# A change to a kernel

A Trainium2 kernel in raw Bass. Each change is traced through the code before it is run; then its result is given, and at the end why.

## The inputs

From the reference program:

~~~python
D_MODEL = 1024
BATCH = 1
SEQ = 512
DEPTH = 1
N_META = 16
BLOCK = 128
PAD = BLOCK - N_META
WINDOW = 128
A_HEADS = 8
A_KV_HEADS = 2
A_HEAD_DIM = 64
B_HEADS = 8
B_HEAD_DIM = 64
B_Q_RANK = 256
B_KV_RANK = 128
IDX_HEADS = 4
IDX_DIM = 64
TOPK_MAX = 256
N_BUCKETS = 32
MAX_DISTANCE = 128
TOTAL_HEADS = A_HEADS + B_HEADS
D_FF = -(-8 * D_MODEL // (3 * 256)) * 256
EPS = 1e-6
NEG = -1e30
IN_WIDTHS = (A_HEADS * A_HEAD_DIM, A_KV_HEADS * A_HEAD_DIM, A_KV_HEADS * A_HEAD_DIM,
             B_Q_RANK, B_KV_RANK, IDX_HEADS * IDX_DIM, IDX_DIM, IDX_HEADS, 2 * D_MODEL)
IN_SPLITS = tuple(sum(IN_WIDTHS[:i + 1]) for i in range(len(IN_WIDTHS) - 1))
D_IN = sum(IN_WIDTHS)
HEAD_DIM = 64
A_HEADS_2 = D_MODEL // 256
A_V_DIM = 2 * HEAD_DIM
A_WIDTH = A_HEADS_2 * A_V_DIM
B_HEADS_2 = D_MODEL // 128
B_KV_HEADS = max(1, B_HEADS_2 // 4)
B_GROUP = B_HEADS_2 // B_KV_HEADS
B_WIDTH = B_HEADS_2 * HEAD_DIM
D_FF_2 = -(-8 * D_MODEL // (3 * 256)) * 256
VA_W = A_WIDTH
def setup_inputs(seed=0):
    out = dict(first_inputs(seed))
    for name, value in second_inputs(seed + 1).items():
        if name != "x":
            out[name + "_2"] = value
    return out
def setup_inputs(seed=0):
    import zlib
    import numpy as np
    out = dict(_drawn_inputs(seed))
    spreads = {}
    factors = {'b_gates': 8.0,
     'q_norm_g': 8.0,
     'kv_norm_g': 4.826,
     'idx_k_ln_g': 3.27,
     'idx_k_ln_b': 5.704,
     'sinks': 8.0,
     'norm_mix_2': 3.536,
     'lambda_q1_2': 8.0,
     'lambda_k1_2': 3.091,
     'subln_gain_2': 6.679,
     'sink_logits_2': 64.0,
     'norm_ffn_2': 4.061,
     'norm_final_2': 8.052,
     'lambda_q2_2': 8.0,
     'lambda_k2_2': 8.0}
    for name, (base, spread) in spreads.items():
        noise = np.random.default_rng([zlib.crc32(name.encode()), seed]).standard_normal(out[name].shape)
        drawn = base * np.exp(spread * noise) if base else spread * noise
        out[name] = jnp.asarray(drawn.astype(out[name].dtype))
    for name, factor in factors.items():
        out[name] = (out[name] * factor).astype(out[name].dtype)
    return out
~~~

## The kernel

This version passes the check below. Parts that the changes do not touch are left out, as marked.

~~~python
from contextlib import ExitStack
import numpy as np
import concourse.bass as bass
from concourse import mybir
F32 = mybir.dt.float32
F32R = mybir.dt.float32r
BF16 = mybir.dt.bfloat16
I32 = mybir.dt.int32
ACT = mybir.ActivationFunctionType
ALU = mybir.AluOpType
AX_X = mybir.AxisListType.X
P = 128
D = 1024
KD = D // P
SEQ = 512
HT = SEQ // 2
NB = SEQ // P
META = 16
NKEY = META + SEQ
# ... lines 20 to 23 left out
NFH = max(FPARTS)
# ... lines 25 to 41 left out
HN_ROW = 576
# ... lines 43 to 80 left out
PAIR0, LOAD0, AFTER = {}, {}, {}
_pairs = _loads = 0
for _i, (_n, _s, _kc, _d) in enumerate(PHASES):
    PAIR0[_n], LOAD0[_n] = _pairs, _loads
# ... lines 85 to 90 left out
ROW = {}
NROWS = 0
# ... lines 93 to 97 left out
class Tally:
    def __init__(self, eng, sem):
        self.eng, self.sem, self.n, self.off = eng, sem, 0, 0
    def link(self, ins):
        ins.then_inc(self.sem, 1)
        self.n += 1
        self.eng.wait_ge(self.sem, self.off + self.n)
# ... lines 105 to 132 left out
def window2_units():
    for i in range(NB):
        lo, hi = max(i - 1, 0), min(i + 1, NB - 1)
# ... lines 136 to 167 left out
def build(nc, t, out):
    with ExitStack() as ctx:
        def sem(name):
            return ctx.enter_context(nc.semaphore(name))
# ... lines 172 to 181 left out
        hT = keep("hT", [P, KD, SEQ])
        stage = keep("stage", [P, 2, NFH * P])
        wh = keep("wh", [P, 2, NFH * P], F32R)
        wl = keep("wl", [P, 2, NFH * P], F32R)
        Rk = keep("Rk", [P, NKEY])
        R = Rk[:, META:NKEY]
# ... lines 188 to 190 left out
        gvec = keep("gvec", [P, NROWS])
# ... lines 192 to 205 left out
        Rmeta = keep("Rmeta", [P, 2, META])
# ... lines 207 to 228 left out
        hn = hn_rows[:, :, :, HN_ROW - NKEY:]
# ... lines 230 to 327 left out
        psS = ctx.enter_context(nc.psum_tensor("psS", [P, 4, 512], F32))
        def x_bank(k):
            return (psL[:, k % 2, :], psS[:, 2 + k % 2, :])[k // 2 % 2]
# ... lines 331 to 334 left out
        def kz_banks(c):
            return psT if c % 2 else psL
        def vB_bank(c):
            return (psL[:, 0, :], psL[:, 1, :], psT[:, 0, :], psT[:, 1, :], psL[:, 0, :])[c]
        psT = ctx.enter_context(nc.psum_tensor("psT", [P, 2, 512], F32))
        def fin_bank(n, half):
            return ((psS[:, 2, :], psS[:, 3, :]), (psL[:, 0, :], psL[:, 1, :]), (psS[:, 0, :], psS[:, 1, :]), (psT[:, 0, :], psS[:, 2, :]))[n][half]
        def last_bank(half, b):
            return (psS if half else psL)[:, b, 0:HT]
        fA_row = nc.dram_tensor("bias_row_A", [NH, LEN_A], F32).ap()
        fB_row = nc.dram_tensor("bias_row_B", [NH, LEN_B], F32).ap()
        fA_dram = nc.dram_tensor("bias_by_distance_A", [P, NH, LEN_A + 1], F32).ap()
        fB_dram = nc.dram_tensor("bias_by_distance_B", [P, NH, LEN_B + 1], F32).ap()
        w_in = [sem(f"w_in{b}") for b in range(2)]
        hi = [sem(f"hi{b}") for b in range(2)]
        lo = [sem(f"lo{b}") for b in range(2)]
        mm = [sem(f"mm{b}") for b in range(2)]
        ev = [sem(f"ev{b}") for b in range(2)]
        x_in = [sem(f"x_in{q}") for q in range(4)]
        dve_own = sem("dve_own")
# ... lines 355 to 362 stand in the diff
        nat_t, nat_taken, nat_ok, key_t, key_taken, bqhi, bqlo = [
            sem(n) for n in "nat_t nat_taken nat_ok key_t key_taken bqhi bqlo".split()]
        kz_mm, kz_even, kz_odd, vB_mm, vB_a, vB_d, cm8_ok, biasM_ok, vm8_ok = [
            sem(n) for n in "kz_mm kz_even kz_odd vB_mm vB_a vB_d cm8_ok biasM_ok vm8_ok".split()]
        lg_mm, lg_taken, lg_used = [sem(n) for n in "lg_mm lg_taken lg_used".split()]
        sel_ok, top_ok = sem("sel_ok"), sem("top_ok")
        th_ok = [sem(f"th_ok{b}") for b in range(2)]
        ph = {}
        for n in ("w1", "la", "df", "w2"):
            ph[n] = {k: sem(f"{n}_{k}") for k in "s neg p pt ptx pv meta es on".split()}
        oT_mm, o_hi, o_lo = [sem(n) for n in "oT_mm o_hi o_lo".split()]
        mix_ok, mix_hi, mix_lo, t_ok, hid_ok, hid_hi, hid_lo = [
            sem(n) for n in "mix_ok mix_hi mix_lo t_ok hid_ok hid_hi hid_lo".split()]
        h_sq, h_sq2, hg_hi, hg_lo = [sem(n) for n in "h_sq h_sq2 hg_hi hg_lo".split()]
        biasD_ok, biasW_ok, dist_ok, df_sum, y_sq, lam_e = [
            sem(n) for n in "biasD_ok biasW_ok dist_ok df_sum y_sq lam_e".split()]
        recip_ok, kbm_ok = sem("recip_ok"), sem("kbm_ok")
        hg_ok, xt_sum, xt_hi, xt_lo = [sem(n) for n in "hg_ok xt_sum xt_hi xt_lo".split()]
        ws_sum, ws_hi, ws_lo = [sem(n) for n in "ws_sum ws_hi ws_lo".split()]
        acc_x, acc_y, out_x, out_y, out_z, gate_ok = [sem(n) for n in "acc_x acc_y out_x out_y out_z gate_ok".split()]
        fin_gain, fin_rms, fin_out = sem("fin_gain"), sem("fin_rms"), sem("fin_out")
        last_mm, last_add, last_sq, last_sum_ok = sem("last_mm"), sem("last_add"), sem("last_sq"), sem("last_sum_ok")
        fin_t, fin_ok = [sem("fin_t0"), sem("fin_t1")], [sem("fin_ok0"), sem("fin_ok1")]
# ... lines 386 to 391 left out
        def _(sp):
            def load(name, i, b, src, col, piece=0, width=P):
                kc = KC[name]
                slot = stage[:, b, 0:kc * P].rearrange("p (k n) -> p k n", k=kc)
                if piece == 0 and not (name == "kv1" and isinstance(i, int) and i == 0):
                    sp.wait_ge(lo[b], PAIR0[name] + i)
# ... lines 398 to 400 left out
            for q in range(4):
                sp.dma_start(xin[:, :, q * XQ:(q + 1) * XQ], t["x"][0].rearrange("(n p) d -> p n d", p=P)[:, :, q * XQ:(q + 1) * XQ]).then_inc(x_in[q], 16)
                if q == 1:
                    load("kv1", 0, 0, win1, kv_cols[0])
# ... lines 405 to 407 left out
            load("kv1", 0, 1, win1, kv_cols[1])
# ... lines 409 to 411 left out
            for n in range(2, 4):
                load("kv1", 1, n % 2, win1, kv_cols[n])
# ... lines 414 to 470 left out
        def _(pool):
# ... lines 472 to 483 left out
            pool.memset(ones[:], 1.0).then_inc(consts, 1)
            pool.wait_ge(consts, 1)
# ... lines 486 to 488 left out
            pool.affine_select(out=causal[:], in_=causal[:], compare_op=ALU.is_ge, fill=NEG, base=NKEY - P,
                               pattern=[[-1, NKEY]], channel_multiplier=1).then_inc(zeros, 1)
# ... lines 491 to 500 left out
            def low(name, i, b):
                pool.wait_ge(hi[b], PAIR0[name] + i + 1)
                n = KC[name] * P
                pool.tensor_tensor(wl[:, b, 0:n], stage[:, b, 0:n], wh[:, b, 0:n].bitcast(F32), ALU.subtract).then_inc(lo[b], 1)
# ... lines 505 to 544 left out
            for b in range(2):
                pool.wait_ge(mm[b], PAIR0["br1"])
# ... lines 547 to 549 left out
            pool.wait_ge(ev[1], PAIR0["kv2"] + 1)
            pool.memset(m8d[:, :, 4 * META:], 0.0).then_inc(zeros, 1)
# ... lines 552 to 559 left out
            def stack_maps_meta(u):
# ... lines 561 to 564 left out
                pool.tensor_copy(m8d[:, i % 2, h * META:(h + 1) * META], W6[:, u % 3, 0, 0:META]).then_inc(ph["df"]["meta"], 1)
# ... lines 566 to 569 left out
            for b in range(2):
                pool.wait_ge(ev[b], PAIR0["kv2"] + 4)
            pool.tensor_copy(vm8[:, 0:4], vaT[:, :, 0:META].unsqueeze(2).broadcast_to([P, 4, NH, META])).then_inc(vm8_ok, 1)
            low_pair("qa2", 0)
            pool.wait_ge(ev[1], PAIR0["kv2"] + 5)
# ... lines 575 to 588 left out
            pool.wait_ge(zeros, 2)
# ... lines 590 to 597 left out
            for u in range(2, 16):
# ... lines 599 to 601 left out
                elif u < 4:
# ... lines 603 to 607 left out
        def _(act):
            act.preload_act_table(ACT.Exp)
            act.dma_start(rows[0:KD, :], t["attn_norm_g"].rearrange("a (k p) -> (a k) p", p=P)).then_inc(g1_in, 16)
            act.dma_start(metain[:, 0, :], t["meta_tokens"]).then_inc(meta_in, 16)
            act.dma_start(metain[:, 1, :], t["meta_tokens_2"]).then_inc(meta_in, 16)
            def high(name, i, b):
                act.wait_ge(w_in[b], 16 * (LOAD0[name] + LOADS[name]) + i * (16 * LOADS[name]))
                if not (name == "kv1" and isinstance(i, int) and i == 0):
                    act.wait_ge(mm[b], PAIR0[name] + i)
                n = KC[name] * P
                act.activation(wh[:, b, 0:n], stage[:, b, 0:n], ACT.Copy).then_inc(hi[b], 1)
            def high_next(name, i, last):
                if not last:
                    high(name, i + 1, 0)
                elif AFTER[name]:
                    high(AFTER[name], 0, 0)
            def only_high(name):
                if PAIRS[name] == 2:
                    high(name, 0, 1)
                    high_next(name, 0, False)
                elif PAIRS[name] > 2:
                    with act.Fori(0, PAIRS[name] - 1) as i:
                        high(name, i, 1)
# ... lines 631 to 649 stand in the diff
            for n in range(NB - 1):
# ... lines 651 to 657 stand in the diff
            act.activation(lam[:, 2:4], lam[:, 0:2], ACT.Exp).then_inc(lam_e, 1)
            only_high("bq1")
            high("iq1", 0, 1)
            act.wait_ge(ssq_in, 1)
            for k in range(2):
                g = ROW["q_norm_g"] + k
                act.activation(bqg[:, 0, k, :], bqT[:, k, :], ACT.Copy, scale=gvec[:, g:g + 1]).then_inc(bqhi, 1)
            for i in range(2):
                high("aq1", 0, i)
            high("aq1", 1, 0)
            high("aq1", 1, 1)
            act.wait_ge(key_t, 1)
            act.activation(cT[:, META:NKEY], psS[:, 0, :], ACT.Copy)
            act.activation(cT[:, 0:META], psT[:, 0, 0:META], ACT.Copy).then_inc(key_taken, 1)
            def relu_of(u0, u1):
                for u in range(u0, u1):
                    K = META + P * (u // 4 + 1)
# ... lines 675 to 683 left out
            high("uq1", 0, 0)
            relu_of(4, 8)
            high("uq1", 0, 1)
            relu_of(8, 9)
            high("uq1", 1, 0)
            relu_of(9, 10)
            high("uq1", 1, 1)
            high("gates1", 0, 0)
            relu_of(10, 13)
            high("gates1", 0, 1)
            relu_of(13, 16)
            def gate_high(l, j):
                for step in range(2 * KD):
                    if GATE_START[l][step] == j and (l == 2 or step):
                        if step % 2 == 0:
                            high(f"gates{l}", step // 2, 1)
                        else:
                            high_next(f"gates{l}", step // 2, step == 2 * KD - 1)
            def gate_tanh(l, j):
                for step in range(2 * KD):
                    if GATE_DONE[l][step] == j - 2:
                        i, b = divmod(step, 2)
                        act.wait_ge(ev[b], PAIR0[f"gates{l}"] + i + 1)
                        bias = bhalf[:, step:step + 1] if l == 1 else 0.0
                        act.activation(gate[:, step, :], tmp[:, b, :], ACT.Tanh, bias=bias, scale=0.5).then_inc(th_ok[b], 1)
            def mask_block(i):
                K = META + P * (i + 1)
                act.wait_ge(top_ok, i + 1)
                act.activation(selm[:, i, 0:K], acc[:, i, 0:K], ACT.Relu, bias=mask, scale=2.0 ** -27).then_inc(sel_ok, 1)
# ... lines 713 to 719 left out
            def take_turn(p, n, width, dst):
# ... lines 721 to 724 left out
                act.activation(dst[:, n % deep, 0:width], psT[:, n % 2, 0:width], ACT.Copy).then_inc(p["ptx"], 1)
            def heads_high(m, dst, gain=1.0, before={}):
                for i in range(NB):
# ... lines 728 to 730 left out
                    act.activation(dst[:, 0, :, i * P:(i + 1) * P], psS[:, i, :].rearrange("p (c q) -> p c q", c=4),
                                   ACT.Copy, scale=gain).then_inc(o_hi, 1)
# ... lines 733 to 746 left out
            def odd_keys(c):
                act.wait_ge(kz_mm, c + 1)
                act.activation(as_halves(kz[HD:P, c, :], NKEY), kz_banks(c)[HD:P, :, 0:NKEY // 2], ACT.Copy).then_inc(kz_odd, 1)
# ... lines 750 to 752 left out
            def values_odd(c):
                act.wait_ge(vB_mm, c + 1)
                act.activation(vB[:, c, :], vB_bank(c), ACT.Copy).then_inc(vB_a, 1)
# ... lines 756 to 767 left out
            def branches(l):
                name, m0 = f"br{l}", (l - 1) * KD
                def pair(i, last):
# ... lines 771 to 774 left out
                    act.activation(mix[:, 0, bass.ds(i, 1), :], mix32[:, 2, :], ACT.Copy).then_inc(mix_hi, 1)
# ... lines 776 to 779 left out
            def squares_and_gain(name, norm, grow):
                def chunk(i, b):
                    act.wait_ge(ev[b], PAIR0[name] + i + 1)
                    act.wait_ge(h_sq2, 2 * i + (squares_cleared(norm) + b))
                    act.activation(hn[:, 0, bass.ds(2 * i + b, 1), META:], hT[:, bass.ds(2 * i + b, 1), :], ACT.Copy,
                                   scale=gvec[:, bass.ds(2 * i + (grow + b), 1)]).then_inc(hg_hi, 1)
                    act.activation(sq[:], hT[:, bass.ds(2 * i + b, 1), :], ACT.Square).then_inc(h_sq, 1)
                    act.activation(hg[:, bass.ds(2 * i + b, 1), :], hT[:, bass.ds(2 * i + b, 1), :], ACT.Copy,
                                   scale=gvec[:, bass.ds(2 * i + (grow + b), 1)]).then_inc(hg_ok, 1)
# ... lines 789 to 796 left out
            def sum_high(pair, half):
# ... lines 798 to 801 left out
                act.activation(wsh[:, cols], wsum[:, cols], ACT.Copy).then_inc(ws_hi, 1)
            def second_high(name, i):
                act.wait_ge(w_in[1], 16 * (LOAD0[name] + LOADS[name]) + i * (16 * LOADS[name]))
                act.wait_ge(mm[1], PAIR0[name] + i)
                act.activation(wh[:, 1, SEQ:2 * SEQ], stage[:, 1, SEQ:2 * SEQ], ACT.Copy).then_inc(hi[1], 1)
            def token_sum_high(l, n):
                act.wait_ge(xt_sum, 4 * (l - 1) + n + 1)
                act.activation(xt[:, 0, TOKEN_SUMS[n]], (ta, tb)[n % 2][:], ACT.Copy).then_inc(xt_hi, 1)
            def inner_high(i, f0):
                act.wait_ge(hid_ok, f0 + i + 1)
                act.activation(hid[:, 0, i, :], ft[:, 4, :], ACT.Copy).then_inc(hid_hi, 1)
            def swiglu(l, part):
# ... lines 814 to 818 left out
                for i in range(plain):
                    if i:
                        high_next(name, i, False)
                    act.wait_ge(ev[0], PAIR0[name] + i + 1)
                    act.activation(ft[:, 1, :], ft[:, 0, :], ACT.Tanh, scale=0.5).then_inc(t_ok, 1)
# ... lines 824 to 840 left out
                for i, n in pairs_:
                    last = i == pairs_[-1][0]
                    act.wait_ge(acc_x, 3 * n + 1)
                    act.activation(part_x[:, 0:HT], psS[:, 0, 0:HT], ACT.Copy).then_inc(out_x, 1)
                    high(name, i + 1, 0)
                    act.wait_ge(mm[1], PAIR0[name] + i + 1)
                    act.activation(part_z[:, 0:HT], psS[:, 3, 0:HT], ACT.Copy).then_inc(out_z, 1)
                    act.wait_ge(acc_y, 2 * n + 1)
                    act.activation(part_z[:, HT:], psS[:, 2, 0:HT], ACT.Copy).then_inc(out_y, 1)
                    high(name, i + 1, 1)
                    act.wait_ge(acc_x, 3 * n + 2)
                    act.activation(part_x[:, HT:], psS[:, 0, 0:HT], ACT.Copy).then_inc(out_x, 1)
                    act.wait_ge(gate_ok, 2 * n + 1)
                    act.activation(ft[:, 1, :], ft[:, 0, :], ACT.Tanh, scale=0.5).then_inc(t_ok, 1)
                    act.wait_ge(gate_ok, 2 * n + 2)
                    act.activation(tanh2[:], ft[:, 2, :], ACT.Tanh, scale=0.5).then_inc(t_ok, 1)
# ... lines 857 to 874 left out
            def chunk1(i, b):
                act.wait_ge(ev[b], PAIR0[name] + i + 1)
                act.wait_ge(h_sq2, 2 * i + (squares_cleared(1) + b))
                n = bass.ds(2 * i + b, 1)
                act.activation(hn[:, 0, n, META:], hT[:, n, :], ACT.Copy, scale=g12[:, n]).then_inc(hg_hi, 1)
                act.activation(tmp[:, 0, :], hT[:, n, :], ACT.Square)
                act.activation(tmp[:, 1, :], hT[:, n, :], ACT.Square,
                               scale=gvec[:, bass.ds(2 * i + (ROW["final_norm_g"] + b), 1)]).then_inc(h_sq, 1)
# ... lines 883 to 888 left out
            act.wait_ge(mm[1], PAIR0[name])
            act.activation(hn[:, 0, :, 0:META], metaT[:, 1, :, :], ACT.Copy).then_inc(mhi, 1)
            for i in range(PAIRS[name]):
                pair1(i, i == PAIRS[name] - 1)
            def middle_meta():
                act.wait_ge(ev[0], PAIR0["kv2"] + PAIRS["kv2"])
                act.activation(kbm[:, 0:NEAR], kbz[:, META:META + NEAR], ACT.Copy)
                act.activation(kbm[:, NEAR:NEAR + META], kbz[:, 0:META], ACT.Copy)
                act.activation(kbm[:, NEAR + META:], kbz[:, META + NEAR:NKEY], ACT.Copy).then_inc(kbm_ok, 1)
# ... lines 898 to 935 left out
            def chunk2(i, b):
                act.wait_ge(ev[b], PAIR0[name] + i + 1)
                act.wait_ge(h_sq2, 2 * i + (squares_cleared(3) + b))
                act.activation(sq[:], hT[:, bass.ds(2 * i + b, 1), :], ACT.Square).then_inc(h_sq, 1)
                act.activation(hgf[:, bass.ds(2 * i + b, 1), :], hT[:, bass.ds(2 * i + b, 1), :], ACT.Copy,
                               scale=gvec[:, bass.ds(2 * i + (ROW["norm_final_2"] + b), 1)]).then_inc(fin_gain, 1)
# ... lines 942 to 955 left out
            def last_squares(half, b):
                act.wait_ge(last_add, 2 * half + b + 1)
                cols = slice(half * HT, (half + 1) * HT)
                act.activation(tmp[:, b, cols], hT[:, KD - 2 + b, cols], ACT.Square).then_inc(last_sq, 1)
            def last_gain(half, b):
                cols = slice(half * HT, (half + 1) * HT)
                g = ROW["norm_final_2"] + KD - 2 + b
                act.activation(hgf[:, KD - 2 + b, cols], hT[:, KD - 2 + b, cols], ACT.Copy, scale=gvec[:, g:g + 1]).then_inc(fin_gain, 1)
            def rows_out(n, half):
                act.wait_ge(fin_rms, n // 2 + 1)
                act.wait_ge(fin_t[half], n + 1)
                act.activation(yout[:, n, half * SEQ:(half + 1) * SEQ], fin_bank(n, half), ACT.Copy, scale=rs[:, n:n + 1]).then_inc(fin_ok[1], 1)
# ... lines 968 to 980 left out
        def _(v):
# ... lines 982 to 984 left out
            def low(name, i, b, by_pool=POOL_LOW):
                if name in by_pool:
                    return
                v.wait_ge(hi[b], PAIR0[name] + i + 1)
                n = KC[name] * P
                v.tensor_tensor(wl[:, b, 0:n], stage[:, b, 0:n], wh[:, b, 0:n].bitcast(F32), ALU.subtract).then_inc(lo[b], 1)
            def low_next(name, i, last):
                if not last:
                    low(name, i + 1, 0)
                elif AFTER[name]:
                    low(AFTER[name], 0, 0)
            def done(name, i, b):
                v.wait_ge(mm[b], PAIR0[name] + i + 1)
# ... lines 998 to 1003 left out
                step = rst[0:parts, 0:n]
                c = 3 / 8
                dv.link(v.tensor_scalar(y.bitcast(I32), x.bitcast(I32), -0.5, RSQRT_SEED, ALU.mult, ALU.add))
                dv.link(v.tensor_tensor(step, y, y, ALU.mult))
                dv.link(v.tensor_tensor(step, step, x, ALU.mult))
                dv.link(v.scalar_tensor_tensor(out=step, in0=step, scalar=-10 / 3, in1=step, op0=ALU.add, op1=ALU.mult))
                dv.link(v.scalar_tensor_tensor(out=y, in0=step, scalar=5.0, in1=y, op0=ALU.add, op1=ALU.mult))
                dv.link(v.scalar_tensor_tensor(out=step, in0=y, scalar=-0.5 * c ** 3, in1=y, op0=ALU.mult, op1=ALU.mult))
                dv.link(v.tensor_tensor(step, step, x, ALU.mult))
                ins = v.scalar_tensor_tensor(out=y, in0=step, scalar=1.5 * c, in1=y, op0=ALU.add, op1=ALU.mult)
                if done:
                    ins.then_inc(done[0], 1)
                    v.wait_ge(*done)
                else:
                    dv.link(ins)
            def diagonals(dst, r):
# ... lines 1020 to 1029 stand in the diff
            v.wait_ge(gvec_ok, 1)
            def meta_low(count):
                v.wait_ge(mhi, count)
                v.tensor_tensor(hn[:, 1, :, 0:META], metaT[:, count - 1, :, :], hn[:, 0, :, 0:META].bitcast(F32), ALU.subtract).then_inc(mlo, 1)
            def meta_squares(n):
                dv.link(v.tensor_tensor_reduce(out=squares[0:META, :], in0=metain[:, n, :], in1=metain[:, n, :], scale=1.0, scalar=0.0,
                                               op0=ALU.mult, op1=ALU.add, accum_out=st[0:META, 0, 4 + n:5 + n]))
            def meta_gain(l, name):
# ... lines 1038 to 1068 stand in the diff
            for n in range(2):
                v.tensor_scalar(meta_diag[:, n, :], ident[0:META, 0:META], rs[0:META, 4 + n:5 + n], None, ALU.mult)
            diagonals(diag, rs[:, 0:4]).then_inc(diag_ok, 1)
            low("kv1", 1, 0)
# ... lines 1073 to 1079 stand in the diff
                g = ROW["subln_gain_2"]
                dv.link(v.tensor_scalar(subg[:], gvec[:, g:g + 1], 1.0 - LAMBDA0, None, ALU.mult))
                g1, g2 = ROW["final_norm_g"], ROW["norm_mix_2"]
                dv.link(v.tensor_tensor(g12[:], gvec[:, g1:g1 + KD], gvec[:, g2:g2 + KD], ALU.mult))
                dv.link(v.tensor_scalar(bhalf[:], gvec[:, b0:b0 + 2 * KD], 0.5, None, ALU.mult))
                v.wait_ge(lam_in, 64)
                dv.link(v.tensor_tensor_reduce(out=lamj[:], in0=lam4[:, 0, :], in1=lam4[:, 1, :], scale=1.0, scalar=0.0,
                                               op0=ALU.mult, op1=ALU.add, accum_out=lam[:, 0:1]))
                dv.link(v.tensor_tensor_reduce(out=lamj[:], in0=lam4[:, 2, :], in1=lam4[:, 3, :], scale=1.0, scalar=0.0,
                                               op0=ALU.mult, op1=ALU.add, accum_out=lam[:, 1:2]))
                v.memset(lamj[:, 0:1], 0.0).then_inc(lam_sum, 1)
                v.wait_ge(f_mm, 1)
                v.tensor_copy(fA[:], psL[0:NH, 0, 0:LEN_A]).then_inc(fA_ok, 1)
                v.wait_ge(f_mm, 2)
                v.tensor_copy(fB[:, 0:512], psL[0:NH, 1, :])
                v.tensor_copy(fB[:, 512:LEN_B], psT[0:NH, 0, 0:LEN_B - 512]).then_inc(fA_ok, 1)
            def take_keys(name, i, b, dst):
                done(name, i, b)
                v.tensor_tensor(as_halves(dst, NKEY), psS[:, 2 * b:2 * b + 2, 0:NKEY // 2], as_halves(Rk[:], NKEY), ALU.mult).then_inc(ev[b], 1)
            def take_scaled(name, i, b, dst, by, scale=1.0):
                done(name, i, b)
                v.scalar_tensor_tensor(out=dst, in0=psL[:, b, :], scalar=scale, in1=by, op0=ALU.mult, op1=ALU.mult).then_inc(ev[b], 1)
            keys = [bkvT[:], ikwT[:], akz[:], avT[:]]
            for i in range(2):
                if i:
                    low("kv1", i, 1)
                take_keys("kv1", i, 0, keys[2 * i])
                if i:
                    low_next("kv1", i, True)
                take_keys("kv1", i, 1, keys[2 * i + 1])
# ... lines 1110 to 1112 left out
            take_scaled("bq1", 0, 0, bqT[:, 0, :], R)
            low("iq1", 0, 0, ())
            take_scaled("bq1", 0, 1, bqT[:, 1, :], R)
            low("iq1", 0, 1, ())
            v.wait_ge(ev[0], PAIR0["bq1"] + 1)
            v.wait_ge(ev[1], PAIR0["bq1"] + 1)
# ... lines 1119 to 1124 left out
            v.wait_ge(zeros, 1)
            v.wait_ge(nat_t, 1)
            for n, dst in enumerate((cn, ikn, avn)):
                dv.link(v.tensor_copy(dst[:, 0:NB, :], psS[:, n, :].rearrange("p (c f) -> p c f", c=NB)))
                ins = v.tensor_copy(dst[0:META, MC, :], psT[0:META, 0, n * P:(n + 1) * P])
# ... lines 1130 to 1189 left out
            v.wait_ge(bcast, 2)
            v.tensor_copy(sq[:], psT[:, 1, :]).then_inc(R_ok, 1)
            v.wait_ge(R_ok, 2)
# ... lines 1193 to 1203 left out
            def gate_part(l, j):
                for step in range(2 * KD):
                    if GATE_DONE[l][step] == j - 1:
# ... lines 1207 to 1210 left out
                        v.tensor_tensor(tmp[:, b, :], psL[:, b, :], R, ALU.mult).then_inc(ev[b], 1)
# ... lines 1212 to 1235 left out
            def heads_low(m, dst, gain=1.0, before=None):
                for i in range(NB):
# ... lines 1238 to 1241 left out
                    v.scalar_tensor_tensor(out=dst[:, 1, :, c], in0=psS[:, i, :].rearrange("p (c q) -> p c q", c=4), scalar=gain,
                                           in1=dst[:, 0, :, c].bitcast(F32), op0=ALU.mult, op1=ALU.subtract).then_inc(o_lo, 1)
# ... lines 1244 to 1277 left out
            def stack_meta(p, u, i, h, cols, dst):
# ... lines 1279 to 1281 left out
                v.tensor_copy(dst[:, i % 2, h * META:(h + 1) * META], cols).then_inc(p["meta"], 1)
            units = list(latent_units())
            p = ph["la"]
            for t in range(len(units) // 2 + 4):
                for u in (2 * t, 2 * t + 1) if 2 * t < len(units) else ():
# ... lines 1287 to 1289 left out
                    if u >= 4:
                        v.wait_ge(p["pt"], TURN[NH][u - 4] + 1)
                        v.wait_ge(p["meta"], u - 3)
# ... lines 1293 to 1309 left out
            def branches(l):
                name, m0 = f"br{l}", (l - 1) * KD
                def pair(i, last):
# ... lines 1313 to 1319 left out
                    for b in range(2):
                        v.wait_ge(ev[b], PAIR0[name] + i + 1)
# ... lines 1322 to 1335 left out
            def gain_low(n, count, gains, grow):
                v.wait_ge(hg_hi, count + 1)
                v.scalar_tensor_tensor(out=hn[:, 1, bass.ds(n, 1), META:], in0=hT[:, bass.ds(n, 1), :], scalar=gains[:, bass.ds(n + grow, 1)],
                                       in1=hn[:, 0, bass.ds(n, 1), META:].bitcast(F32), op0=ALU.mult, op1=ALU.subtract).then_inc(hg_lo, 1)
# ... lines 1340 to 1389 left out
            def second_low(name, i):
                v.wait_ge(hi[1], PAIR0[name] + i + 1)
                v.tensor_tensor(wl[:, 1, SEQ:2 * SEQ], stage[:, 1, SEQ:2 * SEQ], wh[:, 1, SEQ:2 * SEQ].bitcast(F32), ALU.subtract).then_inc(lo[1], 1)
# ... lines 1393 to 1395 left out
            def times_up(name, i, b, up, f0, gated, between=None):
                done(name, up, b)
                v.tensor_tensor(ft[:, 3, :], psL[:, b, :], R, ALU.mult).then_inc(ev[b], 1)
                if between:
                    between()
                v.wait_ge(ev[b], PAIR0[name] + up + 1)
# ... lines 1402 to 1405 left out
            def swiglu(l, part, head=None):
                name, f0, pairs_ = f"gu{l}{'abc'[part]}", before_part(l, part), gate_pairs(l, part)
                first, pair0 = pairs_[0]
                for i in range(first):
                    if i == 0:
# ... lines 1411 to 1415 left out
                        v.wait_ge(bcast, head[1])
                        v.tensor_copy(R, psT[:, 1, :]).then_inc(R_ok, 1)
                        v.wait_ge(R_ok, head[1])
# ... lines 1419 to 1425 left out
                    v.tensor_tensor(ft[:, 0, :], psL[:, 0, :], R, ALU.mult).then_inc(ev[0], 1)
# ... lines 1427 to 1443 left out
                for i, n in pairs_:
# ... lines 1445 to 1453 left out
                    v.tensor_tensor(ft[:, 0, :], ft[:, 0, :], R, ALU.mult).then_inc(gate_ok, 1)
# ... lines 1455 to 1459 left out
                    v.wait_ge(ev[1], PAIR0[name] + i + 1)
                    v.tensor_tensor(ft[:, 2, :], ft[:, 2, :], R, ALU.mult).then_inc(gate_ok, 1)
# ... lines 1462 to 1479 left out
            def add_down(name, i, b):
                done(name, i, b)
                n = bass.ds(2 * i + b, 1)
                v.tensor_tensor(hT[:, n, :], hT[:, n, :], psL[:, b, :], ALU.add).then_inc(ev[b], 1)
# ... lines 1484 to 1532 left out
            v.wait_ge(bcast, 4)
            v.tensor_copy(Rk[:, 0:META], Rmeta[:, 1, :])
            v.tensor_copy(R, psT[:, 1, :])
            v.tensor_copy(tmp[:, 1, :], psT[:, 0, :]).then_inc(R_ok, 1)
            v.wait_ge(R_ok, 4)
# ... lines 1538 to 1584 left out
            for j in range(16 + 5):
                if j == 2:
                    take_scaled("qb2", 1, 1, qbT[:, 3, :], R, QSCALE)
                if j < 16:
                    i, h = divmod(j, 4)
                    for m in range(2):
# ... lines 1591 to 1595 left out
                        if j >= 3 and m == 0:
                            v.wait_ge(p["pt"], TURN[4][j - 3] + 1)
                            v.wait_ge(p["meta"], j - 2)
# ... lines 1599 to 1620 left out
            for j in range(len(units) + 6):
                for u in (j, j + 1) if j < len(units) and j % 2 == 0 else ():
# ... lines 1623 to 1625 left out
                    if u >= 4:
                        v.wait_ge(p["pt"], TURN[NH][u - 4] + 1)
                        v.wait_ge(p["meta"], u - 3)
# ... lines 1629 to 1692 left out
            v.tensor_scalar(hgf[:, KD - 2, HT:], hT[:, KD - 2, HT:], gvec[:, g:g + 1], None, ALU.mult).then_inc(fin_gain, 1)
# ... lines 1694 to 1698 left out
        def _(pe):
            def product(name, i, b, x, meta=0, made=None, between={}):
                pe.wait_ge(lo[b], PAIR0[name] + i + 1)
                if not (name == "kv1" and isinstance(i, int) and i == 0):
                    pe.wait_ge(ev[b], PAIR0[name] + i)
                kc = KC[name]
                parts = [(psL[:, b, :], META, NKEY)] if x is hn else [(psL[:, b, :], 0, SEQ)]
                if meta:
                    half = NKEY // 2
                    parts = [(psS[:, 2 * b + 1, 0:half], half, NKEY), (psS[:, 2 * b, 0:half], 0, half)]
                for m, (dst, c0, c1) in enumerate(parts):
                    if m and meta > 1:
                        pe.wait_ge(mlo, meta - 1)
                    for k in range(kc):
                        if (m, k) in between:
                            between[m, k]()
                        if made and m == 0:
                            pe.wait_ge(made[0], made[1] + k + 1)
                        for n, (w, part) in enumerate(((wh, 0), (wh, 1), (wl, 0))):
                            ins = pe.matmul(dst, w[:, b, k * P:(k + 1) * P], x[:, part, k, c0:c1], start=k + n == 0, stop=k == kc - 1 and n == 2)
                ins.then_inc(mm[b], 1)
            def products(name, x, first=0, meta=0, made=None):
# ... lines 1721 to 1728 left out
                else:
                    for i in range(first, PAIRS[name]):
                        for b in range(2):
                            product(name, i, b, x, meta=meta)
            def half_product(dst, weights, c0, x, add=False):
                whi, wlo = weights
                for k in range(KD // 2):
                    cols = slice(c0 + k * P, c0 + (k + 1) * P)
                    for n, (w, part) in enumerate(((whi, 0), (whi, 1), (wlo, 0))):
                        ins = pe.matmul(dst, w[:, cols], x(part, k), start=not add and k + n == 0, stop=k == KD // 2 - 1 and n == 2, skip_group_check=True)
                return ins
            def gate_pair(name, i, n, l):
                first, second, mixed = (wh[:, 0], wl[:, 0]), (wh[:, 1], wl[:, 1]), (wsh[:], wsl[:])
                x, y, z = psS[:, 0, 0:HT], psS[:, 2, 0:HT], psS[:, 3, 0:HT]
                def rows_of(k0, t0):
                    return lambda part, k: hn[:, part, k0 + k, META + t0:META + t0 + HT]
                def token_sums(m):
                    return lambda part, k: xt[:, part, m, k, :]
                pe.wait_ge(lo[0], PAIR0[name] + i + 1)
# ... lines 1748 to 1751 left out
                half_product(psS[:, 1, 0:HT], first, SEQ, rows_of(KD // 2, 0)).then_inc(mm[0], 1)
                pe.wait_ge(lo[1], PAIR0[name] + i + 1)
                pe.wait_ge(xt_lo, 4 * l)
                half_product(z, second, SEQ, token_sums(3)).then_inc(mm[1], 1)
# ... lines 1756 to 1764 left out
                for b in range(2):
                    product(name, i + 1, b, hn)
            def sums(which, col):
                for n in range(NB):
                    ins = pe.matmul(psT[:, 1, col + n:col + n + 1], which[:, n * P:(n + 1) * P], ones[:, 0:1], start=True, stop=True)
                return ins
            def spread_rms(bank, d):
                return pe.matmul(psT[:, bank, :], ones[:], d.rearrange("p n c -> p (n c)"), start=True, stop=True)
            pe.wait_ge(consts, 1)
            pe.wait_ge(g1_in, 16)
            pe.transpose(psT[:, 1, 0:KD], rows[0:KD, :], ident[0:KD, 0:KD]).then_inc(gvec_t, 1)
            def meta_columns():
                pe.wait_ge(meta_in, 32)
                for l in range(2):
                    for k in range(KD):
                        c = l * P + k * META
                        ins = pe.transpose(psT[:, 0, c:c + META], metain[:, l, k * P:(k + 1) * P], ident[0:META, 0:META])
                ins.then_inc(meta_t, 1)
            def other_gains():
                pe.wait_ge(rows_in, 16 * (len(ROWS) - 1))
                pe.wait_ge(gvec_ok, 1)
                pe.transpose(psT[:, 1, 0:NROWS], rows[:], ident[0:NROWS, 0:NROWS]).then_inc(gvec_t, 1)
            def x_columns(k0, k1):
# ... lines 1788 to 1809 stand in the diff
            products("kv1", hn, first=1, meta=1)
            pe.wait_ge(fA_ok, 2)
            products("bq1", hn)
            pe.wait_ge(ev[1], PAIR0["kv1"] + 2)
            pe.wait_ge(ev[0], PAIR0["kv1"] + 2)
            for n, src in enumerate((bkvT, ikwT, avT)):
                for c in range(NB):
                    pe.transpose(psS[:, n, c * P:(c + 1) * P], src[:, META + c * P:META + (c + 1) * P], ident[:])
                ins = pe.transpose(psT[0:META, 0, n * P:(n + 1) * P], src[:, 0:META], ident[:])
            ins.then_inc(nat_t, 1)
            products("iq1", hn)
            pe.wait_ge(ssq_in, 1)
            pe.wait_ge(R_ok, 1)
            sums(sq, 0).then_inc(ssq_mm, 1)
            product("aq1", 0, 0, hn)
            product("aq1", 0, 1, hn)
            pe.wait_ge(nat_ok, 2)
            pe.wait_ge(nat_taken, 1)
            for n, src in enumerate((cn, ikn)):
                for c in range(NB):
                    pe.transpose(psS[:, n, c * P:(c + 1) * P], src[:, c, :], ident[:])
                ins = pe.transpose(psS[:, 3, 0:META] if n else psT[:, 0, 0:META], src[0:META, MC, :], ident[0:META, 0:META])
            ins.then_inc(key_t, 1)
            def spread_second():
                pe.wait_ge(diag_ok, 2)
                spread_rms(1, diag).then_inc(bcast, 1)
            def logits(t):
                def unit():
                    if t == 0:
                        pe.wait_ge(key_taken, 2)
                    elif t >= 2:
# ... lines 1841 to 1851 left out
            product("aq1", 1, 0, hn, between={(0, 3 + 3 * n): logits(n) for n in range(2)})
            product("aq1", 1, 1, hn, between={(0, 2): spread_second, (0, 1): logits(2), (0, 5): logits(3)})
            pe.wait_ge(bqlo, 2)
            product("uq1", 0, 0, bqg)
            logits(4)()
            product("uq1", 0, 1, bqg)
            product("uq1", 1, 0, bqg)
            logits(5)()
            product("uq1", 1, 1, bqg)
            logits(6)()
            def gate_quarters(l, j, part):
                name, before, count = f"gates{l}", sum(GATE_QUARTERS[l][:j]), (GATE_QUARTERS[l] + [0, 0])[j]
                mine = range(before, before + count - count // 2) if part == 0 else range(before + count - count // 2, before + count)
                mine = [quarter for quarter in mine if l == 2 or quarter >= GATE_EARLY]
                for quarter in mine:
                    i, b = divmod(quarter // 4, 2)
                    k0 = quarter % 4 * (KD // 4)
                    if k0 == 0:
                        pe.wait_ge(lo[b], PAIR0[name] + i + 1)
                        pe.wait_ge(ev[b], PAIR0[name] + i)
# ... lines 1872 to 1874 left out
                    if k0 + KD // 4 == KD:
                        ins.then_inc(mm[b], 1)
# ... lines 1877 to 1920 left out
            def head_keys(c):
                if c == 0:
                    for b in range(2):
                        pe.wait_ge(ev[b], PAIR0["br1"])
# ... lines 1925 to 1971 left out
            def latent_turn(n, u, i):
                if u is None:
                    pe.wait_ge(p["meta"], NH * (i + 1))
# ... lines 1975 to 2014 left out
            def layer_rest(l, ssq0, norm):
# ... lines 2016 to 2025 left out
                def norm_sums():
                    pe.wait_ge(h_sq2, squares_cleared(norm) + KD)
                    pe.wait_ge(R_ok, ssq0)
                    sums(sqacc[:, 0, :], 0).then_inc(ssq_mm, 1)
                def norm_spread():
                    pe.wait_ge(diag_ok, ssq0 + 1)
                    spread_rms(1, diag).then_inc(bcast, 1)
# ... lines 2033 to 2043 left out
            def sums_of_both():
                pe.wait_ge(h_sq2, squares_cleared(1) + KD)
                pe.wait_ge(R_ok, 3)
                sums(sqacc[:, 0, :], 0)
                sums(sqacc[:, 1, :], NB).then_inc(ssq_mm, 1)
            def spread_both():
                pe.wait_ge(diag_ok, 4)
                spread_rms(0, diag)
                spread_rms(1, tmp[:, 0, :].rearrange("p (n c) -> p n c", n=NB)).then_inc(bcast, 1)
# ... lines 2053 to 2056 left out
            for b in range(2):
                pe.wait_ge(ev[b], PAIR0["qa2"])
# ... lines 2059 to 2067 left out
            pe.wait_ge(R_ok, 4)
            for c in range(NB):
                pe.transpose(psS[:, 0, c * P:(c + 1) * P], vbT[:, META + c * P:META + (c + 1) * P], ident[:])
            pe.transpose(psT[:, 1, 0:P], vm8[:, 4].rearrange("p h m -> p (h m)"), ident[:]).then_inc(nat_t, 1)
# ... lines 2072 to 2089 left out
            for j in range(16 + 4):
                if 1 < j < 16:
                    map_scores(j)
                for n, u, i in turns_at(j - 2, 4):
                    if u is None:
                        pe.wait_ge(p["meta"], 4 * (i + 1))
# ... lines 2096 to 2099 left out
                if j == 3:
                    for b in range(2):
                        pe.wait_ge(ev[b], PAIR0["gates2"])
# ... lines 2103 to 2116 left out
            for j in range(len(units) + 4):
# ... lines 2118 to 2137 left out
                for n, u, i in turns_at(j - 2):
                    if u is None:
                        pe.wait_ge(p["meta"], NH * (i + 1))
# ... lines 2141 to 2185 left out
            for half in range(2):
                for b in range(2):
                    if half == 0:
                        pe.wait_ge(lo[b], PAIR0[name] + first + 1)
                        pe.wait_ge(ev[b], PAIR0[name] + first)
                    for k in range(KC[name]):
                        if half and b == 0 and k == 4:
                            pe.wait_ge(R_ok, 5)
# ... lines 2194 to 2228 left out
~~~

## The check

Each version is built for the chip and then run in the instruction-level simulator with its race detector on. The run must end, and the outputs must be finite and agree with the reference within bounds. A version can fail by a data race, a semaphore race, a deadlock, NaN or inf, wrong values, a read of memory that it has not written, or a refusal by the build. The simulator fills memory that was never written with NaN and refuses most reads of bytes that still belong to an earlier tile.

## Change 1, to the kernel above

~~~diff
--- before.py
+++ after.py
@@ -355,8 +355,8 @@
         pool_own = sem("pool_own")
         meta_in, g1_in, rows_in, tab_in, vec_in, wuk_in, lam_in, lam_sum = [
             sem(n) for n in "meta_in g1_in rows_in tab_in vec_in wuk_in lam_in lam_sum".split()]
-        consts, zeros, gvec_t, gvec_ok, x_t, x_taken, xlo, x_sq, meta_t, metaT_ok, mhi, mlo = [
-            sem(n) for n in "consts zeros gvec_t gvec_ok x_t x_taken xlo x_sq meta_t metaT_ok mhi mlo".split()]
+        consts, zeros, gvec_t, gvec_ok, x_t, x_high, xT_act, xT_dve, xlo, x_sq, meta_t, metaT_ok, mhi, mlo = [
+            sem(n) for n in "consts zeros gvec_t gvec_ok x_t x_high xT_act xT_dve xlo x_sq meta_t metaT_ok mhi mlo".split()]
         f_mm, fA_ok, f_row, f_out, biasA_in, biasB_in = [sem(n) for n in "f_mm fA_ok f_row f_out biasA_in biasB_in".split()]
         diag_ok, bcast, R_ok, ssq_in, ssq_mm = [
             sem(n) for n in "diag_ok bcast R_ok ssq_in ssq_mm".split()]
@@ -631,19 +631,29 @@
                         high_next(name, i, False)
                 high(name, PAIRS[name] - 1, 1)
                 high_next(name, PAIRS[name] - 1, True)
-            for k in range(KD):
+            def x_gained(k):
                 act.wait_ge(x_t, k + 1)
-                if k == 0:
-                    act.wait_ge(gvec_ok, 1)
+                if 2 <= k < 4:
+                    act.wait_ge(xT_dve, k - 1)
                 g = ROW["attn_norm_g"] + k
-                act.activation(hn[:, 0, k, META:], x_bank(k), ACT.Copy, scale=gvec[:, g:g + 1])
-                act.activation(hT[:, k, :], x_bank(k), ACT.Copy).then_inc(x_taken, 1)
-                if k == 3:
-                    high("kv1", 0, 0)
-                if k == 5:
+                act.activation(hn[:, 0, k, META:], x_bank(k), ACT.Copy, scale=gvec[:, g:g + 1]).then_inc(x_high, 1)
+            def x_kept(k):
+                if k >= 4:
+                    act.wait_ge(xlo, k + 1)
+                act.activation(hT[:, k, :], x_bank(k), ACT.Copy).then_inc(xT_act, 1)
+            act.wait_ge(gvec_ok, 1)
+            for k in range(2):
+                x_gained(k)
+                x_kept(k)
+            high("kv1", 0, 0)
+            for k in range(2, KD):
+                x_gained(k)
+                if k == 4:
                     act.wait_ge(metaT_ok, 1)
                     act.activation(hn[:, 0, :, 0:META], metaT[:, 0, :, :], ACT.Copy).then_inc(mhi, 1)
             high("kv1", 0, 1)
+            x_kept(6)
+            x_kept(7)
             for q in range(4):
                 act.wait_ge(x_in[q], 16)
             act.wait_ge(consts, 1)
@@ -651,7 +661,11 @@
                 if n:
                     act.wait_ge(x_sq, n)
                 act.activation(junk[:], xin[:, n, :], ACT.Square, accum_out=st[:, 0, n:n + 1]).then_inc(x_sq, 1)
+            x_kept(4)
+            x_kept(5)
             high("kv1", 1, 0)
+            act.wait_ge(bcast, 1)
+            act.activation(R, psT[:, 1, :], ACT.Copy).then_inc(R_ok, 1)
             high("kv1", 1, 1)
             high_next("kv1", 1, True)
             act.wait_ge(lam_sum, 1)
@@ -1020,10 +1034,17 @@
                 for n in range(NB):
                     ins = v.tensor_scalar(dst[:, n, :], ident[:], r[:, n:n + 1], None, ALU.mult)
                 return ins
+            def x_kept(k):
+                v.wait_ge(x_t, k + 1)
+                v.tensor_copy(hT[:, k, :], x_bank(k)).then_inc(xT_dve, 1)
             def x_low(k):
                 g = ROW["attn_norm_g"] + k
-                v.wait_ge(x_taken, k + 1)
-                v.scalar_tensor_tensor(out=hn[:, 1, k, META:], in0=hT[:, k, :], scalar=gvec[:, g:g + 1],
+                v.wait_ge(x_high, k + 1)
+                if k < 2:
+                    v.wait_ge(xT_act, k + 1)
+                elif k < 4:
+                    v.wait_ge(xT_dve, k - 1)
+                v.scalar_tensor_tensor(out=hn[:, 1, k, META:], in0=hT[:, k, :] if k < 4 else x_bank(k), scalar=gvec[:, g:g + 1],
                                        in1=hn[:, 0, k, META:].bitcast(F32), op0=ALU.mult, op1=ALU.subtract).then_inc(xlo, 1)
             v.wait_ge(gvec_t, 1)
             v.tensor_copy(gvec[:, 0:KD], psT[:, 1, 0:KD]).then_inc(gvec_ok, 1)
@@ -1038,31 +1059,33 @@
                 return v.tensor_tensor(metaT[:, l, :, :], psT[:, 0, l * P:(l + 1) * P].rearrange("p (k m) -> p k m", k=KD),
                                        spread(gvec[:, ROW[name]:ROW[name] + KD], META), ALU.mult)
             x_low(0)
+            x_kept(2)
             x_low(1)
+            x_kept(3)
+            low("kv1", 0, 0)
+            v.wait_ge(meta_t, 1)
+            meta_gain(0, "attn_norm_g").then_inc(metaT_ok, 1)
+            x_low(2)
+            x_low(3)
+            x_low(4)
+            meta_low(1)
+            x_low(5)
+            x_low(6)
+            x_low(7)
+            low("kv1", 0, 1)
             v.wait_ge(consts, 1)
             v.wait_ge(meta_in, 32)
             meta_squares(0)
-            x_low(2)
-            x_low(3)
-            v.wait_ge(meta_t, 1)
-            meta_gain(0, "attn_norm_g").then_inc(metaT_ok, 1)
-            low("kv1", 0, 0)
             meta_squares(1)
-            x_low(4)
-            x_low(5)
-            meta_low(1)
-            x_low(6)
-            x_low(7)
-            low("kv1", 0, 1)
-            v.wait_ge(gvec_t, 2)
-            v.tensor_copy(gvec[:, KD:], psT[:, 1, KD:NROWS]).then_inc(gvec_ok, 1)
-            v.wait_ge(gvec_ok, 2)
-            meta_gain(1, "norm_mix_2").then_inc(metaT_ok, 1)
             for q in range(4):
                 v.wait_ge(x_in[q], 16)
             for n in range(NB - 1, NB):
                 dv.link(v.tensor_tensor_reduce(out=squares[:], in0=xin[:, n, :], in1=xin[:, n, :], scale=1.0, scalar=0.0,
                                                op0=ALU.mult, op1=ALU.add, accum_out=st[:, 0, n:n + 1]))
+            v.wait_ge(gvec_t, 2)
+            v.tensor_copy(gvec[:, KD:], psT[:, 1, KD:NROWS]).then_inc(gvec_ok, 1)
+            v.wait_ge(gvec_ok, 2)
+            meta_gain(1, "norm_mix_2").then_inc(metaT_ok, 1)
             v.wait_ge(x_sq, NB - 1)
             dv.link(v.tensor_scalar(st[:, 1, 0:6], st[:, 0, 0:6], 1.0 / D, EPS, ALU.mult, ALU.add))
             rsqrt(st[:, 1, 0:6], rs[:, 0:6], 6)
@@ -1073,7 +1096,6 @@
             v.wait_ge(bcast, 1)
             v.tensor_copy(Rk[:, 0:META], psS[:, 0, 3 * P:3 * P + META])
             v.tensor_copy(Rmeta[:], psS[:, 0, 3 * P:3 * P + 2 * META].rearrange("p (l m) -> p l m", l=2))
-            v.tensor_copy(R, psT[:, 1, :]).then_inc(R_ok, 1)
             v.wait_ge(R_ok, 1)
             def start_rest():
                 b0 = ROW["b_gates"]
@@ -1788,22 +1810,47 @@
                 for k in range(k0, k1):
                     if k % 2 == 0:
                         pe.wait_ge(x_in[k // 2], 16)
-                    if k >= 4:
-                        pe.wait_ge(x_taken, k - 3)
+                    if 4 <= k < 6:
+                        pe.wait_ge(xT_act, k - 3)
+                    elif k >= 6:
+                        pe.wait_ge(x_high, k - 3)
+                        pe.wait_ge(xT_dve, k - 5)
                     for n in range(NB):
                         ins = pe.transpose(x_bank(k)[:, n * P:(n + 1) * P], xin[:, n, k * P:(k + 1) * P], ident[:])
                     ins.then_inc(x_t, 1)
+            def first_part(half, k):
+                dst, c0, c1 = ((psS[:, 1, 0:NKEY // 2], NKEY // 2, NKEY), (psS[:, 0, 0:NKEY // 2], 0, NKEY // 2))[half]
+                if half and k == 0:
+                    pe.wait_ge(mlo, 1)
+                pe.wait_ge(xlo, k + 1)
+                for n, (w, part) in enumerate(((wh, 0), (wh, 1), (wl, 0))):
+                    ins = pe.matmul(dst, w[:, 0, k * P:(k + 1) * P], hn[:, part, k, c0:c1], start=k + n == 0, stop=k == KD - 1 and n == 2)
+                return ins
             x_columns(0, 4)
             meta_columns()
-            x_columns(4, KD)
-            product("kv1", 0, 0, hn, meta=2, made=(xlo, 0), between={(1, 4): other_gains})
+            x_columns(4, 6)
+            pe.wait_ge(lo[0], PAIR0["kv1"] + 1)
+            for k in range(2):
+                first_part(0, k)
+            x_columns(6, KD)
+            for k in range(2, 4):
+                first_part(0, k)
+            for k in range(4):
+                first_part(1, k)
+            for k in range(4, KD):
+                for half in range(2):
+                    ins = first_part(half, k)
+            ins.then_inc(mm[0], 1)
+            pe.wait_ge(xT_act, 4)
             def spread_first():
                 pe.wait_ge(diag_ok, 1)
                 pe.wait_ge(gvec_ok, 2)
                 pe.matmul(psS[:, 0, 3 * P:3 * P + 2 * META], ones[0:META, :], meta_diag[:].rearrange("p l m -> p (l m)"), start=True, stop=True)
                 spread_rms(1, diag).then_inc(bcast, 1)
-            product("kv1", 0, 1, hn, meta=1, between={(1, 5): spread_first})
+            product("kv1", 0, 1, hn, meta=1, between={(0, 1): other_gains})
+            spread_first()
             pe.wait_ge(tab_in, 48)
+            pe.wait_ge(xT_act, 6)
             pe.matmul(psL[0:NH, 0, 0:LEN_A], tab[:, 0:NH], hotA[:], start=True, stop=True).then_inc(f_mm, 1)
             pe.matmul(psL[0:NH, 1, :], tab[:, NH:2 * NH], hotB[:, 0:512], start=True, stop=True)
             pe.matmul(psT[0:NH, 0, 0:LEN_B - 512], tab[:, NH:2 * NH], hotB[:, 512:LEN_B], start=True, stop=True).then_inc(f_mm, 1)
~~~

### Trace

1. Hunks in the diff's order.
 - Semaphores: `x_taken` is replaced by `x_high`, `xT_act` and `xT_dve`.
 - ACT start: `x_gained` writes hn part 0 and `x_kept` writes hT for k = 0, 1, 6, 7, 4, 5; `high("kv1",0,0)` moves.
 - ACT later: `x_kept(4)` and `x_kept(5)` come after the squares, and ACT copies psT bank 1 into `R` with `R_ok`.
 - DVE helpers: `x_kept(2)` and `x_kept(3)`; `x_low` reads hT for k<4 and the bank for k>=4.
 - DVE order: the lows, meta work, squares and gvec copy are reshuffled.
 - DVE removal: the `R` copy with `.then_inc(R_ok, 1)` goes, while `v.wait_ge(R_ok, 1)` stays.
 - PE: new waits in `x_columns`, `first_part` in place of the first product, `other_gains` and `spread_first` moved, and waits on `xT_act` 4 and 6.

2. Banks of x. `x_bank` gives k=0,1: psL 0,1; k=2,3: psS 2,3; k=4,5: psL 0,1; k=6,7: psS 2,3. Could a transpose overwrite a bank still being read? For k=4 PE waits `xT_act` 1, k=5 waits 2. ACT reads bank k in `x_gained(k)` and then in `x_kept(k)`, and its queue is strict FIFO, so that count covers both; DVE's `x_low(0)` reads hT. For k=6 the waits are `x_high` 3 and `xT_dve` 1, for k=7 `x_high` 4 and `xT_dve` 2. Those are exactly the two readers of psS 2 and 3. No overwrite.

3. Do ACT and DVE read one bank together? By the Trainium skill's page on PSUM, even two reads collide. For k=2, DVE copies first and ACT waits `xT_dve` 1; for k=3 it waits 2. For k=4, ACT reads, `x_high` becomes 5, DVE's `x_low(4)` reads the bank, `xlo` becomes 5, and `x_kept(4)` waits for `xlo` 5. For k=7 the last wait is `xlo` 8. Every pair is serialized.

4. hT as a DVE operand: `x_low(0)` waits `xT_act` 1, `x_low(1)` waits 2, `x_low(2)` waits `xT_dve` 1, and `x_low(3)` waits 2. The last two are waits by DVE on its own earlier copy. hn part 0 is covered by `x_high` k+1.

5. Late `x_kept` against new matmul output. ACT's order is 0, 1, 6, 7, 4, 5, so `xT_act` 4 means that 6 and 7 were read. PE waits for it before `product("kv1", 0, 1, ...)` writes psS 3 and 2. psL 0 and 1 are next written by the table matmuls, after `pe.wait_ge(xT_act, 6)`. `first_part` writes psS 1 and 0, free of x data. Closed.

6. Accumulation in `first_part`: half 0 goes to psS 1 and half 1 to psS 0, each with start at k=0, n=0 and stop at k=7, n=2. Transposes between them go to psS 2 and 3, so no start clears an open group. Half 1 includes the meta columns and waits `mlo` 1; hn part 0's meta columns precede that through `mhi`. `spread_first` starts a group in psS 0 at column 384 after the group in columns 0 to 263 has ended; only bits are cleared, not data.

7. Deadlock? PE needs `lo[0]` 1 before transposing 6 and 7. DVE reaches that low after `x_kept(3)`, which needs only `x_t` 4, and `hi[0]` comes after ACT's k=1. PE then needs `mlo` 1: DVE needs `mhi`, ACT issues that after `x_gained(4)`, and `metaT_ok` came earlier. `xT_act` 4 needs `xlo` 8, and `x_t` 8 precedes it. ACT passes `high("kv1",1,0)` on `mm[0]` 1 before waiting `bcast`; DVE's `low("kv1",1,0)` needs only that. `spread_first` needs `diag_ok` 1 and `gvec_ok` 2, the latter fed by `other_gains` in the second product. ACT's `bcast` wait is then met, and `high("kv1",1,1)` waits `mm[1]` 1, already passed. No cycle.

8. psT bank 1: `other_gains` writes it, DVE copies it, and PE waits `gvec_ok` 2 before the spread. ACT then reads psT 1 while DVE reads psS 0, different banks. ACT is legal for a PSUM read and an fp32 SBUF write. PE's `R_ok` 1 users find `R` complete.

9. What did the removed DVE line carry? Before, DVE did
 `v.tensor_copy(Rk[:, 0:META], ...)`, `v.tensor_copy(Rmeta[:], ...)`, `v.tensor_copy(R, ...).then_inc(R_ok, 1)`, `v.wait_ge(R_ok, 1)`. The last increment fired after the first two writes in the FIFO, so the wait ordered all three against later DVE reads. Now the first two copies carry no increment. `R_ok` goes from 0 to 1 on ACT, which waited only for `bcast` 1, a PE increment earlier than both copies.

10. Who reads `Rk[:, 0:META]` next? After the wait only definitions and a list follow, and then i=0 runs `take_keys("kv1", 0, 0, keys[0])`. It waits `mm[0]` 1 and multiplies by `as_halves(Rk[:], NKEY)`, all 528 columns including 0 to 15. Could another wait order the copy? `mm[0]` 1 comes from `first_part`, before `bcast`. `take_keys("kv1", 0, 1, ...)` waits `mm[1]` 1, also before `spread_first`. No engine observes the completion of the two copies between them and this read. The `dv.link` calls in `start_rest` are not issued by its definition, and no call of it stands before the loop.

11. Does sharing an engine close this? The Trainium skill's page on VectorE states that the DRAIN does not make a same-engine read-after-write safe and that AWS's compiler treats it as needing a semaphore. One intervening DVE op, here the Rmeta copy, removed the stale read in its measurement, so real values may come out right. That is not a semaphore edge. The kernel waits on its own DVE increments even across several ops, as `x_low(2)` does on `xT_dve` with `x_low(1)` and `x_kept(3)` between. The write of Rk columns 0 to 15 and the read in `take_keys` stay unordered on every schedule.

12. Weighing: banks, counts, accumulation and liveness close. The removed increment leaves a certain unordered pair on Rk's meta columns, at the first `take_keys`. Values would probably agree, so the forecast is that the race detector reports this access pair first; the remaining chance is that it accepts the intervening op.

Verdict before the run: it fails with a data race (chance of passing: 10 in 100).

### Result

The version failed with a data race.

~~~text
RaceCondition: Single-core race (core 0)
READ(Rk_53) without proper synchronization with prior op WRITE(Rk_53) which is DVE instruction #40, but this READ is only synchronized with DVE instructions through #38.
Prior Instruction I-3464 : DVE TensorCopy wait:S[bcast]>=1 out=[dt.float32@Rk_53_set:[[528, 128], [1, 16]]] in=[dt.float32@psS_set+384:[[2048, 128], [1, 16]]] 
Current Instruction I-3468 : DVE TensorTensor wait:S[mm0]>=1 out=[dt.float32@bkvT_115_set:[[528, 128], [1, 528]]] in=[dt.float32@psS_set:[[2048, 128], [512, 2], [1, 264]], dt.float32@Rk_53_set:[[528, 128], [1, 528]]] op=AluOpType.mult  update:S[ev0]++1
~~~

## Trying a fix

Steps 9 and 10 found this fault: prior I-3464, DVE #40, writes `Rk[:, 0:META]`; current I-3468, the first `take_keys`, reads all 528 columns while synchronized only through #38. Linking the later `Rmeta` copy restores the lost DVE completion for both copies.

~~~diff
--- before.py
+++ after.py
@@ -1096,5 +1096,5 @@
             v.wait_ge(bcast, 1)
             v.tensor_copy(Rk[:, 0:META], psS[:, 0, 3 * P:3 * P + META])
-            v.tensor_copy(Rmeta[:], psS[:, 0, 3 * P:3 * P + 2 * META].rearrange("p (l m) -> p l m", l=2))
+            dv.link(v.tensor_copy(Rmeta[:], psS[:, 0, 3 * P:3 * P + 2 * META].rearrange("p (l m) -> p l m", l=2)))
             v.wait_ge(R_ok, 1)
             def start_rest():
~~~

The link makes DVE wait for its `Rmeta` copy, which follows the `Rk` copy in the same queue, so both are complete before `take_keys`. ACT's `R_ok` still covers `R`. `Tally` counts the extra increment itself, and the wait needs no other engine, so no deadlock is added. The remaining risk is a second race hidden behind the first, perhaps in left-out readers that relied on DVE raising `R_ok`. Chance of passing: 88 in 100.

The patched version passed the check.

The run confirms that, with the link in, the check finds no further fault; the patched version was not run on a chip. The link cures the fault: DVE waits again on its own completion, as it did before the change. It adds no wait on another engine, and the `R` copy stays on ACT.

## Why change 1 failed

The Trainium skill's page on VectorE says that the DRAIN does not make a read after a write on the same engine safe: to be ordered, a DVE read after a DVE write needs a wait or an explicit drain. Before the change, DVE's own `R` copy ended the run of three copies, and its increment vouched for the two in front. That page also measured that one intervening DVE op removed the stale read, and the `Rmeta` copy intervenes here, so harm on a chip is unclear.

The trace in hindsight. The forecast of the trace was right, and steps 9 and 10 decided it. Steps 2 to 8 closed banks, accumulation and liveness; the patched version, which adds only the `dv.link`, passed, which supports them for the simulator and settles nothing about a chip. Step 12 left a chance that the checker would accept the intervening op: it did not. Whether values would have agreed stays open, since the failing version stopped at the race.

To carry over. When an instruction that carries an increment moves to another engine, list the earlier unincremented reads and writes on the old engine that a wait for it also covered. Find what orders each before the next access that depends on it, even on that same engine.
